# A change to a kernel

A Trainium2 kernel in raw Bass. Each change is traced through the code before it is run; then its result is given, and at the end why.

## The inputs

From the reference program:

~~~python
D_MODEL = 1024
BATCH = 1
SEQ = 256
DEPTH = 1
HEAD_DIM = 64
DILATED_GROUPS = ((128, 1), (512, 4), (2048, 16))
N_DIL = len(DILATED_GROUPS)
HEADS_PER_GROUP = 8
N_ATTN_HEADS = N_DIL * HEADS_PER_GROUP
ATTN_WIDTH = N_ATTN_HEADS * HEAD_DIM
ATTN_OUT_WIDTH = HEADS_PER_GROUP * HEAD_DIM
ATTN_BLOCK = 128
N_REL_BUCKETS = 32
REL_MAX_DISTANCE = 2048
D_INNER = 2 * D_MODEL
SSM_HEAD_DIM = 64
N_SSM_HEADS = D_INNER // SSM_HEAD_DIM
N_SSM_GROUPS = 4
HEADS_PER_SSM_GROUP = N_SSM_HEADS // N_SSM_GROUPS
D_STATE = 128
CONV_WIDTH = 4
SSD_CHUNK = 128
XBC_WIDTH = D_INNER + 2 * N_SSM_GROUPS * D_STATE
N_BRANCHES = 2
D_FF = -(-8 * D_MODEL // (3 * 256)) * 256
IN_PROJ_WIDTH = 3 * ATTN_WIDTH + D_INNER + XBC_WIDTH + N_SSM_HEADS + N_BRANCHES * D_MODEL
EPS = 1e-6
DEPTH_2 = 4
GRID_W = 64
CTX_LEN = 256
N_MIXERS = 3
D_FF_2 = 4 * D_MODEL
GLA_HEADS = 4
GLA_KEY_DIM = D_MODEL // 2
GLA_VAL_DIM = D_MODEL
GLA_DK = GLA_KEY_DIM // GLA_HEADS
GLA_DV = GLA_VAL_DIM // GLA_HEADS
def setup_inputs(seed=0):
    out = dict(first_inputs(seed))
    for name, value in second_inputs(seed + 1).items():
        if name != "x":
            out[name + "_2"] = value
    return out
def setup_inputs(seed=0):
    import zlib
    import numpy as np
    out = dict(_drawn_inputs(seed))
    spreads = {}
    factors = {'norm1_w': 2.782,
     'conv_b': 3.427,
     'ssm_norm_w': 4.72,
     'norm2_w': 3.795,
     'g_norm_mix_2': 5.091,
     'g_norm_mlp_2': 3.401,
     'gla_b_g_2': 4.261,
     'gla_g_head_2': 8.0,
     'conv_b_pw1_2': 43.289,
     'conv_b_dw_2': 37.326,
     'conv_ln_g_2': 43.538,
     'conv_ln_b_2': 178.795,
     'conv_b_pw2_2': 64.0,
     'attn_g_q_2': 28.379,
     'attn_g_k_2': 25.991,
     'd_skip': 2.9}
    for name, (base, spread) in spreads.items():
        noise = np.random.default_rng([zlib.crc32(name.encode()), seed]).standard_normal(out[name].shape)
        drawn = base * np.exp(spread * noise) if base else spread * noise
        out[name] = __import__('jax').numpy.asarray(drawn.astype(out[name].dtype))
    for name, factor in factors.items():
        out[name] = (out[name] * factor).astype(out[name].dtype)
    return out
~~~

## The kernel

This version passes the check below. Parts that the changes do not touch are left out, as marked.

~~~python
from contextlib import ExitStack
import numpy as np
import concourse.bass as bass
from concourse import mybir
F32 = mybir.dt.float32
F32R = mybir.dt.float32r
ALU = mybir.AluOpType
ACT = mybir.ActivationFunctionType
AX = mybir.AxisListType
P = 128
D = 1024
KC = D // P
S = 256
T2 = 2 * S
# ... lines 15 to 19 left out
MODU = 24
GAPM = 6
HD = 64
# ... lines 23 to 37 left out
LAYERS = 4
FF2 = 4 * D
GH = 4
DV = 256
# ... lines 42 to 53 left out
VEC, NVEC = layout([
    ("norm1", KC), ("norm2", KC), ("final", KC), ("conv_w", 4 * XC), ("conv_b", XC), ("dskip", DI // P),
    ("ssm_norm", DI // P), ("b_mod", LAYERS * MODC), ("g_mix", LAYERS * KC), ("g_mlp", LAYERS * KC),
    ("gla_b", 2 * 2 * GH), ("pw1_b", 2 * KC), ("dw_w", KC * TAPS), ("dw_b", KC), ("ln_g", KC), ("ln_b", KC),
    ("pw2_b", KC), ("g_q", 1), ("g_k", 1), ("c", 2 * KC), ("dt_b", SSM_HEADS), ("a_log", SSM_HEADS),
    ("g_head", 2 * DV)])
CST, NCST = layout([("ident", P), ("ones", P), ("tri", P), ("blocks", P), ("causal", GCH), ("anticausal", GCH),
                    ("restart", T2), ("strips", 2), ("stripe", 32)])
def constants():
# ... lines 63 to 85 left out
    for g, dil in enumerate(DILATIONS):
# ... lines 87 to 97 left out
    half = HD // 2
    f = i % HD
    for m in range(P):
        if f[m] < half:
            rope[m + half, m] = -1.0
        else:
            rope[m - half, m] = 1.0
    rope[:, P:P + S] = np.cos(ang).T[f % half]
    rope[:, P + S:] = np.sin(ang).T[f % half]
# ... lines 107 to 121 left out
    def own(self, name):
        return self.sems[name], self.value("m " + name)
SEMS = (["raw_loaded%d" % i for i in range(RAW)] + [
    "first_loaded", "params_loaded", "tables_loaded", "x_loaded", "ctx_loaded", "first_summed", "rel_table", "rel_stored", "rel_loaded0", "rel_loaded1", "wg2_loaded",
    "rope_loaded", "result_ready", "stored",
    "cond_ready", "mod_ready", "mod_taken", "mod_rows", "mod_rows_taken", "hi_ready", "lo_ready", "chunk_ready", "chunk_taken", "part_ready", "part_hi", "part_lo",
    "dve_step", "act_step", "norm_input", "square_ready", "square_summed", "sum_ready", "stat_read", "rstd_ready",
    "gate_ready", "rel_rows", "cin_ready", "conv_ready", "xbc_ready",
    "scores_ready", "piece_ready", "fill_taken", "z_sig", "z_gated", "logits_taken", "neg_max", "exp_ready", "recip_ready", "probs_ready", "turned_ready",
    "turned_taken", "values_ready",
    "y_gated", "gates_used", "dt_abs", "dt_log", "dta_ready", "sums_ready", "xs_turned", "xs_taken", "b_turned", "b_taken",
    "toend_in", "toend_exp", "toend_ready", "state_ready", "state_taken", "cb_ready", "cb_taken",
    "spread_ready", "gap_ready", "decay_ready", "spread_exp", "mix_ready", "y_ready", "y_taken",
    "zg_ready", "z_ready", "zlog_ready", "cum_ready", "expb_ready", "gaps_ready", "kd_exp", "kd_ready",
    "kdt_ready", "kdt_taken", "att_ready", "att_taken", "s_ready", "s_taken", "o_ready", "o_taken", "osq_ready",
    "ot_ready", "ot_taken", "tapw_ready", "strips_ready", "strips_taken", "strips_joined",
    "dw_based", "dw_ready", "mean_summed", "mean_ready", "mean_taken", "centred", "ln_ready",
    "diag_ready", "head_squares", "heads_summed", "qstat_read", "qn_ready", "rot_ready", "rot_taken"])
def unit_plan():
    u = []
    def run(what, n):
        u.extend((what, k) for k in range(n))
    run("q", 6)
    run("k", 6)
    run("v", 6)
    run("z", 8)
    run("attn_branch", 4)
    run("xbc", 12)
    run("dt", 1)
    run("gates", 8)
    run("ssm", 8)
    run("out", 4)
    for p, n in enumerate((8, 8, 6)):
        run(("ffn_in", p), n)
        run(("ffn_out", p), 4)
    for i in range(LAYERS):
        if i % 3 == 0:
            run(("gla_g1", i // 3), 1)
            run(("gla_qk", i // 3), 4)
            run(("gla_v", i // 3), 4)
            run(("gla_r", i // 3), 4)
            run(("gla_out", i // 3), 4)
        elif i % 3 == 1:
            run("pw1", 8)
            run("pw2", 4)
        else:
            run("att_k", 2)
            run("att_v", 1)
            run("att_q", 4)
            run("att_out", 4)
        for p in range(4):
            run((("mlp_in", i), p), 4)
            run((("mlp_out", i), p), 4)
    ring = []
    for n, block in enumerate(u):
        ring.append(block)
# ... lines 178 to 186 stand in the diff
        return [(what[0][1] + 2, m) for m in range(GAPM)]
    if k == 3 and what in (("gla_out", 0), "pw2", "att_out"):
        return [((("gla_out", 0), "pw2", "att_out").index(what) + 1, m) for m in range(GAPM, 2 * GAPM)]
    return []
def mod_beside(what, k):
    if what in ("q", "k", "v"):
# ... lines 193 to 199 stand in the diff
            return layer + 1, 2 * GAPM + n
    return None
def mod_first(layer, m):
    return 2 * GAPM if layer else 18 if m >= 18 else 0
def mod_last(layer, m):
    return m == MODU - 1 or (layer == 0 and m == 17)
def is_mod(what):
    return isinstance(what, tuple) and what[0] == "mod"
def places(ring):
    split = [p for p, (what, k) in enumerate(ring) if not is_mod(what)]
    plain = [p for p, (what, k) in enumerate(ring) if is_mod(what)]
    at = {}
    for n, p in enumerate(split):
        what, k = ring[p]
        if k == 0:
            at[what] = n
    return split, plain, at
class Buffers:
    pass
def place(nc, ctx):
    b = Buffers()
    def sb(stack, name, shape, dt=F32):
        return stack.enter_context(nc.sbuf_tensor(name, shape, dt))
    b.vec = sb(ctx, "vec", [P, NVEC])
    b.cst = sb(ctx, "cst", [P, NCST])
    b.raw = [sb(ctx, f"raw{i}", [P, KC, UC]) for i in range(RAW)]
    b.whi = [sb(ctx, f"whi{i}", [P, KC, UC], F32R) for i in range(SPL)]
    b.wlo = [sb(ctx, f"wlo{i}", [P, KC, UC], F32R) for i in range(SPL)]
    b.x = sb(ctx, "x", [P, KC, T2])
    b.part = [sb(ctx, f"part{i}", [P, T2]) for i in range(4)]
    b.rstd = sb(ctx, "rstd", [P, T2])
    b.cond = sb(ctx, "cond", [P, KC, 32])
    b.modrow = sb(ctx, "modrow", [P, UC])
    b.mod = [sb(ctx, f"mod{i}", [P, 2 * MODC]) for i in range(2)]
    b.modg = [sb(ctx, f"modg{i}", [P, 2 * KC * 2]) for i in range(2)]
    b.sg = [sb(ctx, f"sg{i}", [P, T2]) for i in range(2)]
    b.small = sb(ctx, "small", [P, 64])
    with ExitStack() as one:
        b.xn1 = [sb(one, f"xn1{n}", [P, KC, S], F32R) for n in ("hi", "lo")]
        b.z = sb(one, "z", [P, DI // P, S])
        with ExitStack() as st:
            b.qk = sb(st, "qk", [P, 2 * AW // P, S])
            b.v = sb(st, "v", [P, 2, AW])
            b.ao = [sb(st, f"ao{n}", [P, 4, S], F32R) for n in ("hi", "lo")]
            b.bias = [sb(st, "bias", [P, 2 * NG, S])[:], b.x[:, 0:2 * NG, S:T2]]
            with ExitStack() as tables:
                b.rel = sb(tables, "rel", [BUCKETS, 384 * (1 + NG)])
                b.relb = sb(tables, "relb", [BUCKETS, NG * GROUP_HEADS])
                b.reltab = sb(tables, "reltab", [GROUP_HEADS, NG, 384])
            b.logits = [sb(st, f"logits{i}", [P, 2, NG, S]) for i in range(2)]
            b.turned = sb(st, "turned", [P, 4 * NG, P])
        b.attn_out = sb(one, "attn_branch_out", [P, KC, S])
        b.xs = sb(one, "xs", [P, DI // P, S])
        with ExitStack() as st:
            b.bc = sb(st, "bc", [P, 2 * SSM_G, S])
            with ExitStack() as cv:
# ... lines 256 to 271 left out
    with ExitStack() as st:
        b.gqk = sb(st, "gqk", [P, 2 * GH, T2])
        b.gv = sb(st, "gv", [P, 4, D])
        b.silu = sb(st, "silu", [P, KC, T2])
        b.go = sb(st, "go", [P, 4, DV])
# ... lines 277 to 282 left out
        b.gs2 = [[b.sg[i][:, j * DV:(j + 1) * DV] for j in range(2)] for i in range(2)]
    with ExitStack() as st:
# ... lines 285 to 288 left out
        b.tapw = [sb(st, f"tapw{i}", [P, 4 * n, 32]) for i, n in enumerate(TAP_GROUPS)]
# ... lines 290 to 296 left out
    b.bank = [ctx.enter_context(nc.psum_tensor(f"bank{i}", [P, 512], F32)) for i in range(8)]
# ... lines 298 to 321 left out
def turned_keys(b, h, d):
    return b.gqk[:, GH + h, :].rearrange("p (a t) -> p a t", t=P) if d else b.kdt0[h % 2][:]
def decay_buffers(b, h, d):
    if (h, d) == (0, 1):
        return [b.silu[:, KC - 1 - n, :] for n in range(5)]
# ... lines 327 to 362 left out
def products(nc, b, R, pe, ring):
    mm = nc.tensor.matmul
    g = {"chunks": 0, "unit": 0, "norms": 0, "mods": 0}
    split, plain, at = places(ring)
    bank = b.bank
# ... lines 368 to 416 left out
    def mods(layer, n, bank_of_sums, first):
        for _ in range(n):
            m = g["mods"]
            pos = plain[m]
            assert ring[pos] == (("mod", layer), m - MODU * layer)
            w = b.raw[pos % RAW]
            if m == 0:
                pe.wait_ge(R.sems["cond_ready"], 1)
            if m > MODU * layer + first:
                mod_sums(m - 1, layer, bank_of_sums, 0)
            pe.wait_ge(R.sems[f"raw_loaded{pos % RAW}"], 16 * (pos // RAW + 1))
            for kk in range(KC):
                strip = 32 * (kk % 4)
                last = mm(bank_of_sums[strip:strip + 32, 0:UC], b.cond[:, kk, :], w[:, kk, :],
                          start=(kk < 4), stop=(kk >= 4))
            last.then_inc(*R.made("mod_rows"))
            g["mods"] += 1
    def mod_sums(m, layer, bank_of_sums, first):
        pe.wait_ge(R.sems["mod_rows_taken"], m + 1)
        for c in range(2):
            o = UC + 4 * (m - MODU * layer - first) + 2 * c
            last = mm(bank_of_sums[:, o:o + 2], b.modrow[:, c * P:(c + 1) * P], cst("strips"), start=True, stop=True)
        last.then_inc(*R.made("mod_ready"))
    def stage(n, x, t, fresh=False, beside=None, between=None, **kw):
        for k in range(n):
# ... lines 442 to 446 left out
            if mod:
                mods(mod[0], 1, bank[5], mod_first(*mod))
                if mod_last(*mod):
                    mod_sums(MODU * mod[0] + mod[1], mod[0], bank[5], 0)
# ... lines 451 to 464 left out
    stage(6, b.xn1, S, fresh=True)
# ... lines 466 to 473 left out
    stage(6, b.xn1, S, tokens_out=True)
# ... lines 475 to 511 left out
    def values(n):
# ... lines 513 to 517 left out
        for i, (gr, kt) in enumerate(tiles):
# ... lines 519 to 524 left out
    def turn(n):
        j, qt = PAIRS[n]
        for group in turned_groups(qt):
# ... lines 528 to 530 left out
            for i, (odd, gr, kt) in enumerate(group):
# ... lines 532 to 551 left out
    stage(4, b.ao, S, kc=4, fresh=True)
    stage(12, b.xn1, S)
    stage(1, b.xn1, S, tokens_out=True)
# ... lines 555 to 638 left out
    stage(1, b.big, S, fresh=True)
    group_sum(3)
    stage(3, b.big, S)
    stage(4, b.big, S, k0=KC, fresh=True)
    stage(4, b.big, S, fresh=True)
    norm_sum(S)
    for p, n in enumerate((8, 8, 6)):
        stage(n, b.xn1, S, fresh=(p == 0))
        stage(4, b.big, S, kc=n, fresh=True)
    norm_sum(S)
    def gla(i, t):
        last_layer = i == LAYERS - 1
# ... lines 651 to 657 left out
        def weights(h, d):
# ... lines 659 to 663 left out
            for tt in range(4):
                last = nc.tensor.transpose(turn_bank[:, tt * P:(tt + 1) * P], kd[:, tt * P:(tt + 1) * P], ident)
            last.then_inc(*R.made("kdt_ready"))
            qb = gated_queries(b, h, d)
            for n in range(8):
                half = 64 * (n % 2)
                last = mm(gate_bank[half:half + 64, (n // 2) * GCH:(n // 2 + 1) * GCH],
                          kb[:, n * GCH:(n + 1) * GCH], qb[:, n * GCH:(n + 1) * GCH], start=True, stop=True)
            last.then_inc(*R.made("att_ready"))
        def turn(h, c, tiles, out):
            for tt in tiles:
                last = nc.tensor.transpose(out[:, tt * P:(tt + 1) * P], b.go[:, tt, c * P:(c + 1) * P], ident)
# ... lines 676 to 682 left out
        pe.wait_ge(R.sems["wg2_loaded"], 16 * (i // 3 + 1))
        stage(1, b.xn, T2, fresh=True, single=True)
        pe.wait_ge(R.sems["chunk_taken"], 2 * at[("gla_qk", i // 3)])
        stage(4, b.xn, T2, beside=first_gates)
        stage(4, b.xn, T2, tokens_out=True, beside=first_weights)
        for _ in slow_unit(b.xn, t):
            pass
        pe.wait_ge(R.sems["chunk_taken"], 2 * at[("gla_r", i // 3)])
        CHUNK = ((4, 5, 6, 7, 0, 1, 2, 3), (7, 6, 5, 4, 3, 2, 1, 0))
        for h in range(GH):
            ahead = h + 1 < GH
            beside = slow_unit(b.xn, t) if ahead else iter(())
            pe.wait_ge(*R.answered("kdt_ready", "kdt_taken"))
            pe.wait_ge(*R.answered("att_ready", "att_taken"))
            if ahead:
                gate_input(h + 1, 0)
            for s in range(8):
                n = [CHUNK[d][s] for d in range(2)]
                half = [64 * (n[d] % 2) for d in range(2)]
                vv = [b.gv[half[d]:half[d] + 64, n[d] // 2, h * DV:(h + 1) * DV] for d in range(2)]
                out = [o_bank[n[d] // 4][half[d]:half[d] + 64, (n[d] // 2 % 2) * DV:(n[d] // 2 % 2 + 1) * DV]
                       for d in range(2)]
                with_o = s >= 4 or not last_layer
                if with_o:
                    if s == 0 and h:
                        pe.wait_ge(*R.next("o_taken"))
                    for d in range(2):
                        last = mm(out[d], b.att[h % 2][d][half[d]:half[d] + 64, n[d] // 2, :], vv[d],
                                  start=(s % 4 == 0), stop=False)
                if s:
                    pe.wait_ge(*R.next("s_taken", 2))
                if s < 7:
                    for d in range(2):
                        mm(bank[d][:, 0:DV], turned_keys(b, h, d)[half[d]:half[d] + 64, n[d] // 2, :], vv[d],
                           start=True, stop=True).then_inc(*R.made("s_ready"))
                if s and with_o:
                    for d in range(2):
                        last = mm(out[d], gated_queries(b, h, d)[:, n[d] * GCH:(n[d] + 1) * GCH],
                                  b.gs2[d][s % 2], start=False, stop=(s % 4 == 3))
                if s % 4 == 3 and with_o:
                    last.then_inc(*R.made("o_ready"))
                if h and s in (1, 2):
                    if s == 1:
                        pe.wait_ge(*R.next("o_taken"))
                    else:
                        pe.wait_ge(*R.next("ot_taken"))
                    turn(h - 1, s - 1, range(t // P), turn_bank)
                if ahead and s in (3, 7):
                    if h and s == 3:
                        pe.wait_ge(*R.next("ot_taken"))
                    weights(h + 1, s // 4)
                if not ahead and not last_layer and s in (5, 6):
                    if s == 5:
                        pe.wait_ge(*R.next("o_taken"))
                        pe.wait_ge(*R.next("ot_taken"))
                    turn(h, s - 5, range(2, 4), (turn_bank, gate_bank)[s - 5])
# ... lines 739 to 746 stand in the diff
            turn(GH - 1, c, range(2), (turn_bank, gate_bank)[c])
        pe.wait_ge(*R.next("ot_taken", 2))
        pe.wait_ge(R.sems["chunk_taken"], 2 * at[("gla_out", i // 3)])
        stage(4, b.xn, t, fresh=True)
    def conv():
        def depthwise(k):
            pe.wait_ge(R.sems["chunk_taken"], 2 * (at["pw1"] + k + 1))
            pe.wait_ge(*R.next("tapw_ready"))
            if 0 < k < KC - 1:
                pe.wait_ge(*R.next("dw_based"))
            for n in range(TAP_GROUPS[k]):
                for c in range(4):
                    tap = 4 * n + c
                    for r in range(0, P, 32):
                        last = mm(bank[4 + r // 32][32 * c:32 * c + 32, :], b.tapw[k][r:r + 32, tap, :],
                                  b.u[r:r + 32, k, :, tap:tap + S], start=(n == 0), stop=(n == TAP_GROUPS[k] - 1))
            last.then_inc(*R.made("strips_ready"))
        def join(k):
            pe.wait_ge(*R.next("strips_taken", 4))
            for r in range(4):
                last = mm(bank[join_bank(k)][32 * r:32 * r + 32, :], cst("stripe"), b.strip[r][:], start=True, stop=True)
            last.then_inc(*R.made("strips_joined"))
        def join_before(k):
            if k >= 2:
                join(k - 2)
        def depthwise_before(k):
            if k:
                depthwise(k - 1)
        stage(8, b.xn, T2, fresh=True, between=join_before, beside=depthwise_before)
        join(6)
        depthwise(7)
        join(7)
        pe.wait_ge(*R.next("mean_summed", KC - 2))
        mm(bank[5][:, :], ones, b.nmean[:], start=True, stop=False)
        pe.wait_ge(*R.next("dw_ready", KC))
        mm(bank[5][:, :], ones, b.dw[:, KC - 1, :], start=False, stop=True).then_inc(*R.made("mean_ready"))
        pe.wait_ge(*R.next("stat_read"))
        g["norms"] += 1
        for c in range(KC):
            pe.wait_ge(*R.next("square_ready"))
            mm(bank[4][:, :], ones, b.part[c % 4][:], start=(c == 0), stop=(c == KC - 1)) \
                .then_inc(*R.made("first_summed" if c < KC - 1 else "sum_ready"))
        stage(4, b.xn, T2, fresh=True)
    def attention():
        def head_sums(u):
            for n, c in enumerate(HEADS_OF_BLOCK[u]):
                pe.wait_ge(*R.next("head_squares"))
                if u:
                    pe.wait_ge(*R.next("qstat_read"))
                mm(bank[4 + n][:, :], cst("blocks"), b.part[n][:, :], start=True, stop=True) \
                    .then_inc(*R.made("heads_summed"))
        def rotate(u):
            if u == 0:
                pe.wait_ge(R.sems["rope_loaded"], 16)
            for n, c in enumerate(HEADS_OF_BLOCK[u]):
                pe.wait_ge(*R.next("qn_ready"))
# ... lines 803 to 831 left out
        def values(n):
# ... lines 833 to 837 left out
            for i, kt in enumerate(tiles):
# ... lines 839 to 844 left out
        stage(2, b.xn, T2, fresh=True, beside=heads_before)
        stage(1, b.xn, T2, tokens_out=True, beside=lambda k: heads_before(2))
        stage(4, b.xn, T2, beside=lambda k: heads_before(3 + k))
# ... lines 848 to 866 left out
        stage(4, b.xn, T2, fresh=True)
    def gap_sum(i, t, m):
        if i == LAYERS - 1:
            norm_sum(t)
            return
        mods(i + 1, 2, bank[5], m)
        norm_sum(t)
        mods(i + 1, GAPM - 2, bank[5], m)
        mod_sums(MODU * (i + 1) + m + GAPM - 1, i + 1, bank[5], 0)
    for i in range(LAYERS):
        t = S if i == LAYERS - 1 else T2
# ... lines 878 to 884 left out
        gap_sum(i, t, GAPM)
# ... lines 886 to 888 left out
def splits_and_functions(nc, b, R, act, ring):
    fn = nc.scalar.activation
    g = {"unit": 0, "taken": 0, "part": 0}
    blocks, plain, at = places(ring)
    bank = b.bank
# ... lines 894 to 926 left out
    def square(c, src, t):
        if c == 2 or c >= 4:
            act.wait_ge(*R.next("square_summed"))
        fn(b.part[c % 2][:, 0:t], src, ACT.Square).then_inc(*R.made("square_ready"))
# ... lines 931 to 958 left out
    for c in range(KC):
        if c >= 4:
            act.wait_ge(*R.next("first_summed"))
        fn(b.part[c % 4][:, 0:S], b.x[:, c, 0:S], ACT.Square).then_inc(*R.made("square_ready"))
# ... lines 963 to 975 left out
    for n, (j, qt) in enumerate(PAIRS):
# ... lines 977 to 1026 left out
    fn(ab, ab, ACT.Exp, scale=-1.0).then_inc(*R.made("act_step"))
    act.wait_ge(*R.own("act_step"))
    fn(ab, ab, ACT.Ln, bias=1.0).then_inc(*R.made("dt_log"))
# ... lines 1030 to 1048 left out
    def group_squares(gr):
        act.wait_ge(R.sems["y_gated"], 10 + 2 * gr)
        for c in range(2):
            fn(b.part[2 + c][:].rearrange("p (a t) -> p a t", t=S), b.xs[:, 4 * gr + 2 * c:4 * gr + 2 * c + 2, :],
               ACT.Square).then_inc(*R.made("square_ready"))
# ... lines 1054 to 1058 left out
        fn(r, r, ACT.Exp, scale=-0.5).then_inc(*R.made("rstd_ready"))
# ... lines 1060 to 1095 left out
                part(b.big[0][:, 2 * (k - 4) + c, :], width=S)
    stage(8, branches)
    stage(4, taken_squares(S))
    rstd(S, D)
    for c in range(KC):
        part(b.xn1[0][:, c, :], width=S)
    for n in (8, 8, 6):
        def ffn(k):
            chunk()
            room()
            fn(b.sg[0][:, 0:S], bank_of(0)[:, 0:S], ACT.Sigmoid).then_inc(*R.made("gate_ready"))
            R.n["evac"] += 1
            part(b.big[0][:, k, :], width=S, by_chunk=R.value("evac"))
        stage(n, ffn)
        stage(4, taken_squares(S) if n == 6 else None)
    rstd(S, D)
    def operand_parts(i, which, t):
        for c in range(KC):
            act.wait_ge(*R.next("part_ready"))
            p = b.part[g["part"] % 4]
            for s in range(t // S):
                o, sc, sh = s * S, 2 * (which * KC + c) + s, 2 * (3 * which * KC + c) + s
                fn(p[:, o:o + S], p[:, o:o + S], ACT.Identity, scale=b.modg[i % 2][:, sc:sc + 1],
                   bias=b.mod[i % 2][:, sh:sh + 1]).then_inc(*R.made("act_step"))
            act.wait_ge(*R.own("act_step"))
            nc.scalar.copy(b.xn[0][:, c, 0:t], p[:, 0:t]).then_inc(*R.made("part_hi"))
            g["part"] += 1
    def wide_gates(t):
        def body(k):
            for c in range(2):
                chunk()
                room()
                fn(b.sg[c][:, 0:t], bank_of(c)[:, 0:t], ACT.Sigmoid).then_inc(*R.made("gate_ready"))
        return body
    def gla(i, t):
        last_layer = i == LAYERS - 1
        def log_gate(h, d):
            z, ab, eb, enb, cum = decay_buffers(b, h, d)
            act.wait_ge(*R.next("z_ready"))
            fn(ab, z, ACT.Abs).then_inc(*R.made("act_step"))
            act.wait_ge(*R.own("act_step"))
            fn(ab, ab, ACT.Exp, scale=-1.0).then_inc(*R.made("act_step"))
            act.wait_ge(*R.own("act_step"))
            fn(ab, ab, ACT.Ln, bias=1.0).then_inc(*R.made("zlog_ready"))
        def decays(h, d):
            z, ab, eb, enb, cum = decay_buffers(b, h, d)
            act.wait_ge(*R.next("cum_ready"))
            fn(eb, cum, ACT.Exp, scale=1.0 / 16).then_inc(*R.made("expb_ready"))
            fn(enb, cum, ACT.Exp, scale=-1.0 / 16).then_inc(*R.made("expb_ready"))
            act.wait_ge(*R.next("gaps_ready"))
            fn(z, z, ACT.Exp, scale=1.0 / 16).then_inc(*R.made("kd_exp"))
        def turned(h, d):
            act.wait_ge(*R.next("kdt_ready"))
            nc.scalar.copy(turned_keys(b, h, d), bank[5][:].rearrange("p (a t) -> p a t", t=P)) \
                .then_inc(*R.made("kdt_taken"))
        def output_norm(h, half):
# ... lines 1152 to 1158 stand in the diff
                .then_inc(*R.made("act_step"))
            act.wait_ge(*R.own("act_step"))
            fn(b.small[:, 32 + at:34 + at], b.small[:, 16 + at:18 + at], ACT.Exp, scale=-0.5) \
                .then_inc(*R.made("osq_ready"))
        def output_gate(k, c):
            chunk()
            fn(b.silu[:, 2 * k + c, 0:t], bank[2 + c][:, 0:t], ACT.Sigmoid).then_inc(*R.made("gate_ready"))
        def gated_parts(c, n, waits):
            for fc in range(c, c + n):
                act.wait_ge(*R.next("ot_taken", waits if fc == c else 1))
                nc.scalar.copy(b.xn[0][:, fc, 0:t], b.silu[:, fc, 0:t]).then_inc(*R.made("part_hi"))
                g["part"] += 1
        def beside_qk(k):
            R.n["evac"] += 2
            if k < 2:
                log_gate(0, k)
            else:
                decays(0, k - 2)
        def beside_v(k):
            R.n["evac"] += 2
            if 1 <= k < 3:
                turned(0, k - 1)
        stage(1)
        stage(4, beside_qk)
        stage(4, beside_v)
        split()
        output_gate(0, 0)
        output_gate(0, 1)
        g["taken"] += 1
        for h in range(GH):
            ahead = h + 1 < GH
            tables()
            if h:
                output_norm(h - 1, 0)
            if ahead:
                log_gate(h + 1, 0)
                decays(h + 1, 0)
                turned(h + 1, 0)
            else:
                gated_parts(0, 4, 1)
            if not last_layer:
                output_norm(h, 1)
            if ahead:
                log_gate(h + 1, 1)
                decays(h + 1, 1)
                output_gate(h + 1, 0)
                turned(h + 1, 1)
                output_gate(h + 1, 1)
                split()
                g["taken"] += 1
            else:
                gated_parts(4, 2, 1)
        output_norm(GH - 1, 0)
        gated_parts(6, 2, 1 if last_layer else 3)
        stage(4, taken_squares(t))
    def conv():
# ... lines 1215 to 1239 left out
        for c in range(KC):
# ... lines 1241 to 1243 left out
            fn(b.part[c % 4][:], b.dw[:, c, :], ACT.Square).then_inc(*R.made("square_ready"))
# ... lines 1245 to 1257 left out
    def attention():
        def head_rstd(u):
            for n, c in enumerate(HEADS_OF_BLOCK[u]):
# ... lines 1261 to 1267 left out
        def head_squares(u):
            if u:
                head_rstd(u - 1)
            for n, c in enumerate(HEADS_OF_BLOCK[u]):
                R.n["evac"] += 1
                act.wait_ge(R.sems["chunk_taken"], R.value("evac"))
                fn(b.part[n][:], b.aqk[:, c, :], ACT.Square).then_inc(*R.made("head_squares"))
# ... lines 1275 to 1303 left out
    for i in range(LAYERS):
        t = S if i == LAYERS - 1 else T2
# ... lines 1306 to 1327 left out
        for p in range(4):
            stage(4, hidden)
            stage(4, taken_squares(T2) if p == 3 and i < LAYERS - 1 else None, last=(p == 3 and i == LAYERS - 1))
def halves_and_mixes(nc, b, R, pool, ring, dram):
    tt = nc.gpsimd.tensor_tensor
    g = {"part": 0}
    split, plain, at = places(ring)
    def part(hi, lo, src=None, width=None):
        pool.wait_ge(*R.next("part_hi"))
        src = b.part[g["part"] % 4][:, 0:width] if src is None else src
        tt(lo, src, hi, ALU.subtract).then_inc(*R.made("part_lo"))
        g["part"] += 1
    def sum_squares(t, n=KC):
        total = b.part[2][:, 0:t]
        for c in range(1, n - 1):
# ... lines 1343 to 1345 left out
            tt(total, b.part[c % 2][:, 0:t], b.part[0][:, 0:t] if c == 1 else total, ALU.add) \
# ... lines 1347 to 1377 left out
    for i in range(LAYERS):
        t = S if i == LAYERS - 1 else T2
        sum_squares(T2)
        parts_elsewhere(KC)
        if i % 3 == 0:
            pool.wait_ge(R.sems["chunk_taken"], 2 * at[("gla_g1", i // 3)])
            pool.dma_start(b.wg2[:], dram["wg2"][i // 3]).then_inc(R.sems["wg2_loaded"], 16)
            for c in range(KC):
                part(b.xn[0][:, c, 0:t], b.xn[1][:, c, 0:t], src=b.silu[:, c, 0:t])
        elif i % 3 == 1:
            for k in range(KC):
                n = 4 * TAP_GROUPS[k]
                o, w = CST["stripe"][0], VEC["dw_w"][0] + k * TAPS
                tt(b.tapw[k][:], b.cst[:, o:o + 32].unsqueeze(1).to_broadcast([P, n, 32]),
                   b.vec[:, w:w + n].unsqueeze(2).to_broadcast([P, n, 32]), ALU.mult).then_inc(*R.made("tapw_ready"))
            for k in range(KC):
                pool.wait_ge(*R.next("dw_ready"))
                if 0 < k < KC - 1:
                    if k > 1:
                        pool.wait_ge(*R.own("mean_summed"))
                    tt(b.nmean[:], b.dw[:, k, :], b.dw[:, 0, :] if k == 1 else b.nmean[:], ALU.add) \
# ... lines 1399 to 1409 left out
def vectors(nc, b, R, dve, ring):
# ... lines 1411 to 1413 left out
    blocks, plain, at = places(ring)
    bank = b.bank
    def vec(name, c=0, w=1):
        o = VEC[name][0]
        if isinstance(c, int):
            return b.vec[:, o + c:o + c + w]
        return b.vec[:, bass.ds(c + o, w)]
    def cst(name):
        return b.cst[:, CST[name][0]:CST[name][0] + CST[name][1]]
    def at_chunk(buf, c):
        if isinstance(c, int):
            return buf[:, c, :]
        return buf[:, bass.ds(c, 1), :].rearrange("p a t -> p (a t)")
    def step(ins):
        ins.then_inc(*R.made("dve_step"))
        dve.wait_ge(*R.own("dve_step"))
    def split():
        u = g["unit"]
        dve.wait_ge(*R.next("hi_ready"))
        ttn(b.wlo[u % SPL][:], b.raw[blocks[u] % RAW][:], b.whi[u % SPL][:], ALU.subtract).then_inc(*R.made("lo_ready"))
        g["unit"] += 1
    def part(width):
        if g["part"] >= 4:
            dve.wait_ge(*R.next("part_lo"))
        g["part"] += 1
        return b.part[(g["part"] - 1) % 4][:, 0:width]
    def in_place():
        R.n["w part_lo"] += 1
        g["part"] += 1
    def chunk():
        dve.wait_ge(*R.next("chunk_ready"))
    def bank_of(c):
        return bank[2 * (g["taken"] % SPL) + c]
    def stage(n, body, last=False):
        for k in range(n):
            if not (last and k == n - 1):
                split()
            what, number = ring[blocks[g["taken"]]]
            body(k)
            g["taken"] += 1
            beside = mod_beside(what, number)
            if beside:
                take_rows(bank[5])
                if mod_last(*beside):
                    m = mod_first(*beside)
                    take_mods(beside[0], m, beside[1] + 1 - m, bank[5])
    def take_rows(bank_of_rows):
        m = g["rows"]
        dve.wait_ge(R.sems["mod_rows"], m + 1)
        if m:
            dve.wait_ge(R.sems["mod_ready"], m)
        cp(b.modrow[:], bank_of_rows[:, 0:UC]).then_inc(*R.made("mod_rows_taken"))
        g["rows"] += 1
    def take_mods(layer, k, n, sums):
        dve.wait_ge(R.sems["mod_ready"], MODU * layer + k + n)
        m = b.mod[layer % 2][:].rearrange("p (m s) -> p m s", s=2)
# ... lines 1470 to 1478 stand in the diff
                    .then_inc(*R.made("dve_step"))
            dve.wait_ge(*R.own("dve_step"))
    def take_to(buf, t, off=0, reverse=False, scale=None):
        def body(k):
            for c in range(2):
                chunk()
                dst, src = at_chunk(buf, k * 2 + (off + c)), bank_of(c)[:, 0:t]
                if reverse:
                    dst = dst.rearrange("p (a t) -> p a t", t=P)
                    src = src.rearrange("p (a t) -> p a t", t=P)[:, :, ::-1]
                if scale is None:
                    cp(dst, src).then_inc(*R.made("chunk_taken"))
                else:
                    sct(dst, src, scale, None, ALU.mult).then_inc(*R.made("chunk_taken"))
        return body
    def x_ready():
        cp(b.small[:, 62:63], b.small[:, 63:64]).then_inc(*R.made("norm_input"))
    def settle():
        step(cp(b.small[:, 61:62], b.small[:, 63:64]))
    def norm1(name, dst=None):
        dve.wait_ge(*R.next("rstd_ready"))
        for c in range(KC):
            if name == "norm1" and c == 4:
                split()
            if dst is None:
                stt(part(S), b.x[:, c, 0:S], vec(name, c), b.rstd[:, 0:S], ALU.mult, ALU.mult) \
                    .then_inc(*R.made("part_ready"))
            else:
                stt(dst[:, c, 0:S], b.x[:, c, 0:S], vec(name, c), b.rstd[:, 0:S], ALU.mult, ALU.mult) \
                    .then_inc(*R.made("dve_step"))
    step(nc.vector.memset(b.small[:], EPS))
    step(nc.vector.memset(b.cond[:], 0.0))
    dve.wait_ge(R.sems["x_loaded"], 16)
    dve.wait_ge(R.sems["first_loaded"], 32)
    norm1("norm1")
    dve.wait_ge(R.sems["params_loaded"], 48)
    dve.wait_ge(*R.next("gate_ready"))
    ttn(b.cond[:, :, 0:2], vec("c", 0, 16).rearrange("p (k s) -> p k s", s=2),
        b.small[:, 0:16].rearrange("p (k s) -> p k s", s=2), ALU.mult).then_inc(*R.made("cond_ready"))
    stage(6, take_to(b.qk, S, reverse=True))
    dve.wait_ge(*R.next("rel_rows"))
    for gr in range(NG):
        last = ttn(b.reltab[:, gr, :], bank[(4, 6, 7)[gr]][0:GROUP_HEADS, 0:384],
                   b.rel[0:GROUP_HEADS, 384 * (gr + 1):384 * (gr + 2)], ALU.add)
    last.then_inc(*R.made("rel_table"))
    stage(6, take_to(b.qk, S, off=12))
    def take_v(k):
        for c in range(2):
            chunk()
            dst = b.v[:, c, k * UC:(k + 1) * UC] if isinstance(k, int) else b.v[:, c, bass.ds(k * UC, UC)]
            cp(dst, bank_of(c)[:, 0:UC]).then_inc(*R.made("chunk_taken"))
    stage(6, take_v)
    def front(n):
        j, qt = PAIRS[n]
        nk, o, col = P * (qt + 1), P - P * qt, 2 * (n % 2)
        L, bias = b.logits[n % 2], b.bias[j % 2].rearrange("p (o g) k -> p o g k", o=2)
# ... lines 1535 to 1555 left out
    for n, (j, qt) in enumerate(PAIRS):
# ... lines 1557 to 1761 left out
    def norm_mod(i, which, t):
        if i == 0 and which == 0:
            x_ready()
        ahead = i < LAYERS - 1
        for _ in range(2 if ahead else 0):
            take_rows(bank[5])
# ... lines 1768 to 1773 left out
        for c in range(KC):
            if ahead and 1 <= c <= GAPM - 2:
                take_rows(bank[5])
            if ahead and c == GAPM - 1:
                take_mods(i + 1, which * GAPM, GAPM, bank[5])
# ... lines 1779 to 1792 left out
    def gla(i, t):
        last_layer = i == LAYERS - 1
# ... lines 1795 to 1798 left out
        def log_gate(h, d):
            z, ab, eb, enb, cum = decay_buffers(b, h, d)
            dve.wait_ge(*R.next("zg_ready"))
            sct(z, bank[4][:], vec("gla_b", (gi * 2 + d) * GH + h), None, ALU.add).then_inc(*R.made("z_ready"))
# ... lines 1803 to 1813 left out
        def decay(h, d):
            z, kd, eb, kb, cum = decay_buffers(b, h, d)
            q, k = b.gqk[:, h, :], b.gqk[:, GH + h, :]
# ... lines 1817 to 1829 left out
        def update(h, s, d):
# ... lines 1831 to 1833 left out
            if s == 0:
                cp(new, bank[d][:, 0:DV]).then_inc(*R.made("s_taken"))
            else:
                dve.wait_ge(R.sems["s_taken"], R.n["m s_taken"] - 1)
                stt(new, old, b.ends[h % 2][d][:, n:n + 1], bank[d][:, 0:DV], ALU.mult, ALU.add) \
                    .then_inc(*R.made("s_taken"))
        gh = VEC["g_head"][0] + gi * DV
        def scale_output(h, half):
            dve.wait_ge(*R.next("osq_ready"))
            for tt in (2 * half, 2 * half + 1):
                col = 32 + 4 * h + tt
                last = stt(b.go[:, tt, :], bank[6 + half][:, (tt % 2) * DV:(tt % 2 + 1) * DV],
                           b.small[:, col:col + 1], b.vec[:, gh:gh + DV], ALU.mult, ALU.mult)
            last.then_inc(*R.made("o_taken"))
        def gate_output(h, c, o, n, turn_bank):
            dve.wait_ge(*R.next("ot_ready"))
            dve.wait_ge(*R.own("chunk_taken"))
            r = b.silu[:, 2 * h + c, o:o + n]
# ... lines 1852 to 1854 left out
        def take_gate(k, c):
            chunk()
            dve.wait_ge(*R.next("gate_ready"))
            r = b.silu[:, 2 * k + c, 0:t]
            ttn(r, bank[2 + c][:, 0:t], r, ALU.mult).then_inc(*R.made("chunk_taken"))
        END = (GCH - 1, 0)
        def qk(k):
            for c in range(2):
                chunk()
                ch = 2 * k + c
                scale = (D // 2 // GH) ** -0.5 if k < 2 else 1.0
# ... lines 1866 to 1873 left out
                cp(b.gv[:, 2 * c:2 * c + 2, k * UC:(k + 1) * UC], bank_of(c)[:].rearrange("p (a n) -> p a n", a=2)) \
                    .then_inc(*R.made("chunk_taken"))
            if k == 0:
                dve.wait_ge(*R.own("chunk_taken"))
                decay(0, 0)
                decay(0, 1)
            elif k < 3:
                take_weights(0, k - 1)
        stage(1, g1take)
        stage(4, qk)
        stage(4, vtake)
        split()
        take_gate(0, 0)
        g["taken"] += 1
        for h in range(GH):
            ahead = h + 1 < GH
            for s in range(8):
                if s < 7:
                    for d in range(2):
                        update(h, s, d)
                if s == 0:
                    if ahead:
                        log_gate(h + 1, 0)
                    if h:
                        scale_output(h - 1, 0)
                elif s == 1:
                    if h:
                        gate_output(h - 1, 0, 0, t, bank[5])
                    if ahead:
                        sum_gates(h + 1, 0)
                elif s == 2:
                    if h:
                        gate_output(h - 1, 1, 0, t, bank[5])
                    if ahead:
                        decay(h + 1, 0)
                elif s == 3:
                    if ahead:
                        take_weights(h + 1, 0)
                    take_gate(h, 1)
                elif s == 4:
                    if ahead:
                        log_gate(h + 1, 1)
                    if not last_layer:
                        scale_output(h, 1)
                elif s == 5:
                    if ahead:
                        sum_gates(h + 1, 1)
                    elif not last_layer:
                        gate_output(h, 0, S, S, bank[5])
                elif s == 6:
                    if ahead:
                        decay(h + 1, 1)
                    elif not last_layer:
                        gate_output(h, 1, S, S, bank[4])
                elif ahead:
                    take_gate(h + 1, 0)
# ... lines 1930 to 1935 stand in the diff
        stage(4, add_gated(i, 2, t))
    def conv(i):
        for c in range(KC):
            for o in (0, PADT + S):
                nc.vector.memset(b.u[:, c, :, o:o + PADT], 0.0).then_inc(*R.made("dve_step"))
        dve.wait_ge(*R.own("dve_step"))
        def glu(k):
            if k >= 2:
                taps(k - 2)
            chunk()
            dve.wait_ge(*R.next("gate_ready"))
            u = b.u[:, k, :, PADT:PADT + S]
            stt(u, bank_of(0)[:].rearrange("p (s t) -> p s t", s=2), vec("pw1_b", k),
                b.sg[0][:].rearrange("p (s t) -> p s t", s=2), ALU.add, ALU.mult).then_inc(*R.made("chunk_taken", 2))
            R.n["w chunk_ready"] += 1
        def taps(k):
            dve.wait_ge(*R.next("dw_based"))
            acc = b.dw[:, k, :].rearrange("p (s t) -> p s t", s=2)
            for tap in range(4 * TAP_GROUPS[k], TAPS):
                ins = stt(acc, b.u[:, k, :, tap:tap + S], vec("dw_w", k * TAPS + tap), acc, ALU.mult, ALU.add)
                if tap < TAPS - 1:
                    step(ins)
                else:
                    ins.then_inc(*R.made("dw_ready"))
        def own_taps(k):
            acc = b.dw[:, k, :].rearrange("p (s t) -> p s t", s=2)
            for tap in range(4 * TAP_GROUPS[k], TAPS):
                w, u = vec("dw_w", k * TAPS + tap), b.u[:, k, :, tap:tap + S]
                step(sct(acc, u, w, vec("dw_b", k), ALU.mult, ALU.add) if tap == 4 * TAP_GROUPS[k] else
                     stt(acc, u, w, acc, ALU.mult, ALU.add))
            dve.wait_ge(R.sems["strips_joined"], k + 1)
            ttn(b.dw[:, k, :], bank[join_bank(k)][:], b.dw[:, k, :], ALU.add).then_inc(*R.made("dw_ready"))
        stage(8, glu)
        own_taps(6)
        own_taps(7)
        dve.wait_ge(*R.next("mean_taken"))
        for c in range(KC):
            ttn(b.dw[:, c, :], b.dw[:, c, :], b.nmean[:], ALU.subtract).then_inc(*R.made("centred"))
        dve.wait_ge(*R.own("centred"))
        dve.wait_ge(*R.next("rstd_ready"))
        def second_half(c):
            dve.wait_ge(R.sems["part_hi"], first + c + 1)
            ttn(b.xn[1][:, c, :], b.part[(first + c) % 4][:], b.xn[0][:, c, :], ALU.subtract).then_inc(*R.made("part_lo"))
            in_place()
        first = g["part"]
        for c in range(KC):
            stt(b.dw[:, c, :], b.dw[:, c, :], vec("ln_g", c), b.rstd[:], ALU.mult, ALU.mult).then_inc(*R.made("ln_ready"))
            if c:
                second_half(c - 1)
        second_half(KC - 1)
        def take(k):
            for c in range(2):
                chunk()
                ch = 2 * k + c
                step(sct(b.sg[c][:], bank_of(c)[:], vec("pw2_b", ch), None, ALU.add))
                for s, o in streams(T2):
# ... lines 1992 to 1995 left out
    def attention(i):
        cos, sin = b.rope[:, P:P + S], b.rope[:, P + S:P + 2 * S]
        def scale_heads(u):
            for n, c in enumerate(HEADS_OF_BLOCK[u]):
# ... lines 2000 to 2002 left out
        def take_rotated(u):
            for n, c in enumerate(HEADS_OF_BLOCK[u]):
# ... lines 2005 to 2009 left out
        def take_heads(u):
            for n, ch in enumerate(HEADS_OF_BLOCK[u]):
# ... lines 2012 to 2071 left out
    for i in range(LAYERS):
        t = S if i == LAYERS - 1 else T2
# ... lines 2074 to 2087 left out
        for p in range(4):
            stage(4, hidden)
            stage(4, add_gated(i, 5, t), last=(p == 3 and i == LAYERS - 1))
# ... lines 2091 to 2115 left out
def lay_out(a):
# ... lines 2117 to 2123 left out
    cols = {
# ... lines 2125 to 2127 left out
        "b_mod": feat(a["b_mod_2"]), "g_mix": feat(a["g_norm_mix_2"]), "g_mlp": feat(a["g_norm_mlp_2"]),
# ... lines 2129 to 2150 left out
    def one(what, k):
# ... lines 2152 to 2154 left out
        if isinstance(what, tuple):
# ... lines 2156 to 2165 left out
            if kind == "gla_r":
# ... lines 2167 to 2213 left out
    for n, (what, k) in enumerate(plan):
# ... lines 2215 to 2235 left out
~~~

## The check

Each version is built for the chip and then run in the instruction-level simulator with its race detector on. The run must end, and the outputs must be finite and agree with the reference within bounds. A version can fail by a data race, a semaphore race, a deadlock, NaN or inf, wrong values, a read of memory that it has not written, or a refusal by the build. The simulator fills memory that was never written with NaN and refuses most reads of bytes that still belong to an earlier tile.

## Change 1, to the kernel above

~~~diff
--- before.py
+++ after.py
@@ -178,9 +178,12 @@
         if n:
             ring.extend((("mod", layer), m) for layer, m in mods_after(*u[n - 1]))
     return ring
+LAST_SCAN, SCAN_MODS = ("gla_r", (LAYERS - 1) // 3), (MODU - 2 * GAPM) // GH
 def mods_after(what, k):
     if mod_beside(what, k):
         return [mod_beside(what, k)]
+    if what == LAST_SCAN:
+        return [(LAYERS - 1, 2 * GAPM + SCAN_MODS * k + n) for n in range(SCAN_MODS)]
     if k == 3 and what == ("ffn_out", 2):
         return [(1, m) for m in range(GAPM)]
     if k == 3 and isinstance(what, tuple) and what[1] == 3 and what[0][0] == "mlp_out" and what[0][1] < LAYERS - 2:
@@ -193,7 +196,7 @@
         return 0, ("q", "k", "v").index(what) * 6 + k
     if what == "xbc" and k < 6:
         return 0, 18 + k
-    if isinstance(what, tuple) and isinstance(what[0], tuple) and what[0][1] < LAYERS - 1 and what[1] < 2:
+    if isinstance(what, tuple) and isinstance(what[0], tuple) and what[0][1] < LAYERS - 2 and what[1] < 2:
         (kind, layer), p = what
         n = 8 * p + (4 if kind == "mlp_out" else 0) + k
         if n < MODU - 2 * GAPM:
@@ -739,8 +742,12 @@
                 next(beside, None)
                 if ahead and s == 3:
                     gate_input(h + 1, 1)
+                if last_layer and s in (2, 4, 6):
+                    mods(i, 1, bank[7], 2 * GAPM)
             for _ in beside:
                 pass
+        if last_layer:
+            mod_sums(MODU * LAYERS - 1, i, bank[7], 0)
         pe.wait_ge(*R.next("o_taken"))
         pe.wait_ge(*R.next("ot_taken", 1 if last_layer else 2))
         for c in range(2):
@@ -1152,7 +1159,7 @@
             act.wait_ge(*R.next("o_ready"))
             at = 4 * h + 2 * half
             for tt in range(2):
-                fn(b.modrow[:], bank[6 + half][:, tt * DV:(tt + 1) * DV], ACT.Square,
+                fn(b.silu[:, 0, S:T2] if last_layer else b.modrow[:], bank[6 + half][:, tt * DV:(tt + 1) * DV], ACT.Square,
                    accum_out=b.small[:, at + tt:at + tt + 1]).then_inc(*R.made("act_step"))
                 act.wait_ge(*R.own("act_step"))
             fn(b.small[:, 16 + at:18 + at], b.small[:, at:at + 2], ACT.Ln, bias=b.small[:, 63:64], scale=1.0 / DV) \
@@ -1470,9 +1477,11 @@
         ttn(m[:, 2 * k:2 * (k + n), :], sums[:, UC + 4 * k:UC + 4 * (k + n)].rearrange("p (m s) -> p m s", s=2),
             vec("b_mod", layer * MODC + 2 * k, 2 * n).unsqueeze(2).to_broadcast([P, 2 * n, 2]), ALU.add) \
             .then_inc(*R.made("mod_taken"))
-        if k + n == MODU:
+        ready = [which for which in range(2) if k < (8, 20)[which] <= k + n]
+        if ready:
             dve.wait_ge(*R.own("mod_taken"))
-            for which, name in enumerate(("g_mix", "g_mlp")):
+            for which in ready:
+                name = ("g_mix", "g_mlp")[which]
                 sc = m[:, (1 + 3 * which) * KC:(2 + 3 * which) * KC, :]
                 stt(b.modg[layer % 2][:].rearrange("p (n c s) -> p n c s", n=2, s=2)[:, which, :, :], sc, 1.0,
                     vec(name, layer * KC, KC).unsqueeze(2).to_broadcast([P, KC, 2]), ALU.add, ALU.mult) \
@@ -1930,6 +1939,10 @@
                     take_weights(h + 1, 1)
                     split()
                     g["taken"] += 1
+                if last_layer and s in (3, 5, 7):
+                    take_rows(bank[7])
+        if last_layer:
+            take_mods(i, 2 * GAPM, MODU - 2 * GAPM, bank[7])
         scale_output(GH - 1, 0)
         for c in range(2):
             gate_output(GH - 1, c, 0, S, bank[5 - c])
~~~

### Trace

1. The hunks, in order.
 - `mods_after`: `LAST_SCAN = ("gla_r", 1)` and `SCAN_MODS = (24 - 12) // 4 = 3`. Three layer-3 mod units are added for each last-layer `gla_r` block, behind the next block in the ring.
 - `mod_beside`: `LAYERS - 1` becomes `LAYERS - 2`, so layer 2's mlp no longer carries mods.
 - PE `gla`: `mods(i, 1, bank[7], 12)` at s = 2, 4, 6 of each head, and a final `mod_sums(95, ...)`.
 - ACT `output_norm`: the square scratch moves from `b.modrow` to `b.silu[:, 0, S:T2]` in the last layer.
 - DVE `take_mods`: `modg` is formed per half when its scale is complete.
 - DVE `gla`: `take_rows(bank[7])` at s = 3, 5, 7, then `take_mods(3, 12, 12, bank[7])`.

2. Does the order of mods in the ring still match `assert ring[pos] == (("mod", layer), m - MODU * layer)`? Layer 3 gets 0..5 after layer 1's last `mlp_out` (`what[0][1] + 2`), and 6..11 after `att_out`. The scan gives 12 + 3k + n, so k = 0 is 12..14, k = 1 is 15..17, k = 3 is 21..23. Layers 1 and 2 still get 12..23 from the mlps of layers 0 and 1. `mod_beside(("gla_r", 1), k)` is None because `what[0]` is a string. Global numbers run 72..95 with no gap. This closes.

3. Ring positions, counted from gla_r0 = 0: r1 = 1, mods 12..14 at 2..4, r2 = 5, mods 15..17 at 6..8, r3 = 9, mods 18..20 at 10..12, out0 = 13, mods 21..23 at 14..16, out1 = 17. Can a raw slot be waited for by the party that must free it? The loader and RAW are left out, so the test uses consumption order.
 - PE head 0 consumes 12..14; r1 was split before the loop.
 - The split at DVE s = 7 of head 0 is r2, whose ring predecessors include mod 14, consumed by PE at s = 6.
 - Head 1 consumes 15..17 after that split; head 2's split is out0, behind mod 20, consumed at s = 6 of head 2.
 - Head 3 consumes 21..23 after out0 is split.
 Consumption follows ring order, so in-order loading finds no cycle.

4. Do the PE and DVE handshakes cycle? For m = 84, `m > MODU * layer + first` is 84 > 84, false, so no sums are made; sum 83 came from `gap_sum(2, t, GAPM)`. DVE `take_rows` waits `mod_rows` 85 and `mod_ready` 84, both met after PE s = 2. At s = 4 PE's `mod_sums(84)` waits `mod_rows_taken` 85, from DVE s = 3.
 - DVE s = 3 first needs `update` (PE s = 3), `take_weights(h + 1, 0)` (PE `weights` at s = 3) and `take_gate(h, 1)` (a unit finished before this head).
 - At s = 6 PE waits for the row of DVE s = 5, behind `sum_gates(h + 1, 1)`. That follows ACT's `log_gate(h + 1, 1)` and `gate_input(h + 1, 1)`, issued by PE at s = 3. ACT's preceding `turned(h + 1, 0)` needs `weights` at s = 3.
 - At s = 2 of the next head PE waits for DVE s = 7, which needs `take_gate(h + 1, 0)`, `take_weights(h + 1, 1)` and `split()`; PE issues `weights(h + 1, 1)` at s = 7 and drains `beside` before that head ends.
 - In head 3, s = 7 on DVE holds only `take_rows`. `mod_sums(95)` waits 96 rows; `take_mods` waits `mod_ready` 72 + 12 + 12 = 96. `scale_output(GH - 1, 0)` comes after it, and PE waits `o_taken` after its sums.
 No wait points forward.

5. Is bank 7 free in the last layer? `with_o = s >= 4 or not last_layer`. For s = 4..7, CHUNK gives n = 0..3 forward and 3..0 backward, so `o_bank[n // 4]` is entry 0. The evacuations of o use `bank[6 + half]`, and half 1 is under `not last_layer`. States use banks 0 and 1, gates `bank[2 + c]`, z `bank[4]`, turned keys `bank[5]`. The body of `slow_unit` and some helpers are left out; in a non-last layer bank 7 holds outputs during the scan, so the shared helpers there would already collide. The printed uses do not touch it.

6. Bits and collisions in bank 7. The Trainium skill's PSUM page says a first matmul clears the written bits of the whole bank on the quadrants it writes, not the data. Each strip gets kk and kk + 4 within one call, with `start=(kk < 4)`, and no sum is issued between. Sums are single matmuls, so clearing bits costs nothing. Bank 6's open groups are untouched. Rows occupy columns 0..255; sums sit at 256 + 4m + 2c, from 304 to 351, and `take_mods` reads 256 + 48 to 256 + 96. PE's next write to the bank waits `mod_rows_taken`, so a DVE row read never overlaps it; the final read waits `mod_ready` 96.

7. `b.modrow` is now written by DVE while the scan runs. PE reads it in `mod_sums`; the next `take_rows` waits `mod_ready` m. ACT's old scratch write would have raced here, but the last layer now names `b.silu[:, 0, S:T2]`: 256 columns, equal to DV, fp32, in SBUF. Could that half be live? With t = S, gates, products and Pool parts use `0:t`. `decay_buffers(0, 1)` uses chunks 7..3. Its other returns are left out. However, chunk 0 is filled to T2 in layer 0 by `take_gate(0, 0)` before the head loop, so later decay buffers cannot live there. Each scratch write is followed by `act.wait_ge(*R.own("act_step"))`, so the two writes are ordered. Nothing reads the scratch.

8. Is `modg` whole before it is read? Scale 0 is chunks 8..15, units 4..7; scale 1 is chunks 32..39, units 16..19.
 - Layer 0: (0, 18) gives 0 < 8 <= 18, half 0; (18, 6) gives 18 < 20 <= 24, half 1.
 - Layers 1..3: (0, 6) gives none; (6, 6) gives half 0; (12, 12) gives half 1.
 Units 4 and 5 were taken by the earlier call, and `dve.wait_ge(*R.own("mod_taken"))` orders the last add before the product. `vec` was covered by `params_loaded` 48. The earlier write of half 0 goes to `modg[(i + 1) % 2]` while ACT reads `modg[i % 2]`; that buffer's last reads belong to layer i - 1, whose parts were consumed before.

9. Does layer 3 use a unit before it exists? The mixer norm needs chunks 0..15 and `add_gated(i, 2, t)` chunks 16..23, units 0..11, all taken in layer 2. Chunks 24..47 serve the second norm and gate, after `take_mods(3, 12, 12)`. `mod[1]` then held layer 1's values there, already spent.

10. New operands: PE reads fp32 SBUF and writes PSUM, DVE reads PSUM into SBUF, and ACT writes SBUF. All are legal, and no buffer grows.

11. No fault follows from the printed lines. The riskiest new access is the row traffic through `b.modrow` and bank 7 inside the scan, closed by `pe.wait_ge(R.sems["mod_rows_taken"], m + 1)` and `dve.wait_ge(R.sems["mod_ready"], m)`, with bank 7 freed by `with_o`. The remaining risk lies in the left-out loader and helpers. The forecast is a pass.

Verdict before the run: it passes the check (chance of passing: 87 in 100).

### Result

The version passed the check. It also gave the right result on a Trainium2 chip.

## Why change 1 passed

A near version failed with a data race:

~~~text
RaceCondition: Single-core race (core 0)
WRITE(modrow) without proper synchronization with prior op WRITE(modrow) which is Activation instruction #1424, but this WRITE is only synchronized with Activation instructions through #1423.
Prior Instruction I-22714 : ACT Activation wait:S[o_ready]>=9 out=[dt.float32@modrow_set:[[256, 128], [1, 256]], dt.float32@small_set:[[64, 128], [1, 1]]] in=[dt.float32@bank6_set:[[512, 128], [1, 256]], 0, 1, 0] func=ActivationFunctionType.Square  update:S[act_step]++1
Current Instruction I-27939 : DVE TensorCopy wait:S[mod_ready]>=86 out=[dt.float32@modrow_set:[[256, 128], [1, 256]]] in=[dt.float32@bank7_set:[[512, 128], [1, 256]]]  update:S[mod_rows_taken]++1
~~~

From that version to this one:

~~~diff
--- before.py
+++ after.py
@@ -1160,5 +1160,5 @@
             at = 4 * h + 2 * half
             for tt in range(2):
-                fn(b.modrow[:], bank[6 + half][:, tt * DV:(tt + 1) * DV], ACT.Square,
+                fn(b.silu[:, 0, S:T2] if last_layer else b.modrow[:], bank[6 + half][:, tt * DV:(tt + 1) * DV], ACT.Square,
                    accum_out=b.small[:, at + tt:at + tt + 1]).then_inc(*R.made("act_step"))
                 act.wait_ge(*R.own("act_step"))
~~~

The easiest place to break was `b.modrow`. The new `take_rows(bank[7])` makes DVE write it at s = 3, 5, 7 of each last-layer head, in the phase where ACT's `output_norm` used all of it as scratch for the squares. DVE's waits cover PE only: `mod_rows` m + 1 and `mod_ready` m. Nothing in `take_rows` waits for ACT.

The line that keeps it right is `fn(b.silu[:, 0, S:T2] if last_layer else b.modrow[:], ...`. In the last layer t = S, so the printed gates, products and parts of `silu` use columns 0 to 255; the scratch takes the 256 above them. In layer 0 `modrow` stays the scratch, with no row unit inside that scan.

The near version differs in that operand alone. Its message pairs I-22714, the ACT Square waiting `o_ready` >= 9, with I-27939, the DVE copy from bank 7 waiting `mod_ready` >= 86. Layer 0 makes 8 `o_ready`, so 9 is head 0 of the last layer, made by PE at s = 7. Row 86 is DVE's s = 7 row of that head. DVE is synchronized only through ACT #1423, and the Square is #1424. The rule, two writes of the same bytes need an ordering, comes from the message.

The trace in hindsight. The forecast was right. Step 7 decided it: it named the old ACT scratch on `b.modrow` as a race and closed it with the `silu` operand, and the near version's message confirms that. 

Step 3 rested on the left-out loader, step 5 on the left-out body of `slow_unit`, and step 7 partly on the other returns of `decay_buffers`. The pass settles those doubts for the simulator, and the right result on a chip agrees. Step 7 also left untested who held the bytes of `silu` during layers 1 and 2.

To carry over. When work that fills a shared scratch buffer is moved into a phase where another engine already uses that buffer, list that phase's writers and check that a wait orders them or that one gets its own dead bytes, columns above the live width included.
